# A change to a kernel

A Trainium2 kernel in raw Bass. Each change is traced through the code before it is run; then its result is given, and at the end why.

## The inputs

From the reference program:

~~~python
D_MODEL = 1024
BATCH = 1
SEQ = 256
DEPTH = 1
ATT_HEADS = 8
ATT_KV_HEADS = 2
ATT_HEAD_DIM = 64
ATT_GROUP = ATT_HEADS // ATT_KV_HEADS
WINDOW = 128
ATT_BLOCK = 128
RET_HEADS = 4
RET_KEY_DIM = 128
RET_VAL_DIM = 256
RET_CHUNK = 128
D_FF = -(-8 * D_MODEL // (3 * 256)) * 256
EPS = 1e-6
ATT_Q_W = ATT_HEADS * ATT_HEAD_DIM
ATT_KV_W = ATT_KV_HEADS * ATT_HEAD_DIM
RET_QK_W = RET_HEADS * RET_KEY_DIM
RET_V_W = RET_HEADS * RET_VAL_DIM
IN_WIDTHS = (ATT_Q_W, ATT_KV_W, ATT_KV_W, RET_QK_W, RET_QK_W, RET_V_W, RET_V_W, D_MODEL, D_MODEL)
D_IN = sum(IN_WIDTHS)
CHUNK = 64
MIX_A_WIDTH = D_MODEL // 2
MIX_B_WIDTH = D_MODEL - MIX_A_WIDTH
A_GROUPS = 8
A_GROUP_DIM = MIX_A_WIDTH // A_GROUPS
A_BLOCK = 128
B_HEADS = 8
B_HEAD_DIM = MIX_B_WIDTH // B_HEADS
B_LEFT_CHUNKS = 8
B_BAND = (B_LEFT_CHUNKS + 1) * CHUNK
REL_CLIP = 128
PEER_HEADS = 8
PEER_NKEYS = 128
PEER_EXPERTS = PEER_NKEYS * PEER_NKEYS
PEER_QDIM = 256
PEER_HALF = PEER_QDIM // 2
PEER_TOPK = 16
def setup_inputs(seed=0):
    out = dict(first_inputs(seed))
    for name, value in second_inputs(seed + 1).items():
        if name != "x":
            out[name + "_2"] = value
    return out
def setup_inputs(seed=0):
    import zlib
    import numpy as np
    out = dict(_drawn_inputs(seed))
    spreads = {}
    factors = {'norm_mix': 3.041,
     'att_sinks': 9.862,
     'ret_gn_gain': 6.869,
     'norm_ffn': 3.694,
     'ln_mix_g_2': 3.991,
     'gmlp_norm_g_2': 20.04,
     'q_norm_g_2': 8.0,
     'k_norm_g_2': 8.0,
     'rel_bias_2': 22.477,
     'ln_ffn_g_2': 64.0,
     'gmlp_b_s_2': 3.485}
    for name, (base, spread) in spreads.items():
        noise = np.random.default_rng([zlib.crc32(name.encode()), seed]).standard_normal(out[name].shape)
        drawn = base * np.exp(spread * noise) if base else spread * noise
        out[name] = __import__('jax').numpy.asarray(drawn.astype(out[name].dtype))
    for name, factor in factors.items():
        out[name] = (out[name] * factor).astype(out[name].dtype)
    return out
~~~

## The kernel

This version passes the check below. Parts that the changes do not touch are left out, as marked.

~~~python
import math
from contextlib import ExitStack
import concourse.bass as bass
from concourse import mybir
def two_block_kernel(
    nc, x, x_t, w_in, att_sinks, w_att_o, w_ret_o, w_out, norm_ffn, w_gate, w_up, w_down,
    final_norm, seam_cols, w_in_2, gmlp_norm_g_2, gmlp_ws_t, rel_bias_2,
    w_out_2, ln_ffn_g_2, peer_w_query_2, peer_keys_t, peer_uv, out,
):
    f32, f32r, u32 = mybir.dt.float32, mybir.dt.float32r, mybir.dt.uint32
    ALU, ACT, AX = mybir.AluOpType, mybir.ActivationFunctionType, mybir.AxisListType
    ds = bass.ds
    P = 128
    S, D = x.shape[1], x.shape[2]
    TB = S // P
# ... lines 16 to 18 left out
    HEADS, KV_HEADS, HD = 8, 2, 64
# ... lines 20 to 23 left out
    HALF = D // 2
    NKEYS, TOPK, PEER_HEADS = 128, 16, 8
    HP = 2 * PEER_HEADS
    REL = rel_bias_2.shape[2]
    CHUNK = 512
# ... lines 29 to 38 left out
    def numbered(*groups):
        at, first = 0, {}
        for name, count in groups:
            first[name] = at
            at += count
        return first
# ... lines 45 to 52 left out
    MM = numbered(("s_att", 6), ("ret_s", 4), ("o_att", 2), ("ret_state", 2), ("ret_o", 4),
                  ("s_band", 6), ("o_band_0", 1), ("gate", 2), ("o_band_1", 1), ("first_s", 1), ("second_s", 1), ("s_0_1", 1),
                  ("s_1", 2), ("s_2", 2), ("s_3", 2))
# ... lines 56 to 65 left out
    FIRST_HEADS, LAST_HEADS = (0, 1, 4, 5), (2, 3, 6, 7)
    PROBS_AT = {(b, h0 + h): 4 * n + h * (b + 1) for n, (b, h0, hn) in enumerate(SCORE_JOBS) for h in range(hn)}
    G_RET, G_BS, G_Q, G_K, G_MIX, G_COLS = 0, 8, 16, 17, 18, 32
    SC_MIX, SC_AQ, SC_FFN, SC_FINAL, SC_IN2, SC_PEER, SC_COLS = 0, 2, 4, 6, 8, 10, 12
    SCALES = numbered(("norm1", 1), ("norm2", 2), ("final", 1), ("norm4", 2))
# ... lines 71 to 76 stand in the diff
        def sb(name, shape, dt=f32):
            return ctx.enter_context(nc.sbuf_tensor(name, shape, dt))
        def sem(name):
            return ctx.enter_context(nc.semaphore(name))
        RAW, BIG, ARENA = 4 * 2048, TB * IN1 + 512, 12288
        AT_RAW = 0
        AT_BIG = AT_RAW + RAW
        AT_ARENA = AT_BIG + BIG
        AT_SPARE = AT_ARENA + ARENA
        AT_LATE = AT_SPARE + 2 * D
        AT_W = AT_LATE + 4096
        AT_EXTRA = AT_W + 8192
        SLAB = AT_EXTRA + CHUNK
        slab_at = nc.sbuf_base + (-nc.sbuf_base) % 32
        ctx.enter_context(nc.sbuf_tensor("slab", [P, SLAB], f32))
        def at(name, offset, shape, dt=f32):
            return nc.alloc_sbuf_tensor_at(name, shape, dt, offset=slab_at + 4 * offset)
        x_sb = sb("x_sb", [P, TB, D])
        hT = [sb("hT_hi", [P, KD, S], f32r), sb("hT_lo", [P, KD, S], f32r)]
        gains_xT = sb("gains_xT", [P, G_COLS + TB * D])
        gains = gains_xT[:, 0:G_COLS]
        xn = gains_xT[:, G_COLS:G_COLS + TB * D].rearrange("p (b d) -> p b d", b=TB)
# ... lines 99 to 107 stand in the diff
        proj = at("proj", AT_BIG, [P, TB, IN1])
        proj2 = at("proj2", AT_BIG, [P, TB, IN2])
        ffn_row = at("ffn_row", AT_BIG + 2048, [P, D])
        rel_toep = at("rel_toep", AT_BIG + TB * IN2, [P, HEADS, 256])
        final_row = at("final_row", AT_BIG + 7168, [P, D])
        peer_row = at("peer_row", AT_BIG + 10240, [P, D])
        gate_row = at("gate_row", AT_BIG + 11264, [P, HALF])
        junk = at("junk", AT_ARENA, [P, 8, CHUNK])
        probs_of = [at("probs0", AT_ARENA, [P, HEADS, P])[:], at("probs1", AT_ARENA + 1024, [P, HEADS, 2 * P])[:]]
        probs_t = at("probs_t", AT_ARENA + 3072, [P, 24, P])
        qT = at("qT", AT_ARENA + 6144, [P, PAIRS, S])
        kT = at("kT", AT_ARENA + 8192, [P, S])
        ret_qk = at("ret_qk", AT_ARENA + 8704, [P, RH, 2, S])
        attT = [at("attT_hi", AT_ARENA + 10752, [P, 4, S], f32r), at("attT_lo", AT_ARENA, [P, 4, S], f32r)]
        ret_s = xn[:, 0, :].rearrange("p (h c i) -> p h c i", h=RH, c=TB)
        state = xn[:, 1, :].rearrange("p (h v) -> p h v", h=RH)
        ffT = [at("ffT_hi", AT_ARENA, [P, 22, S], f32r), at("ffT_lo", AT_ARENA + 22 * S, [P, 22, S], f32r)]
        ff_rows = xn[:, 0, :].rearrange("p (a b n) -> p a b n", a=2, b=TB)
        ff_silu = xn[:, 1, :].rearrange("p (a b n) -> p a b n", a=2, b=TB)
        kT2 = at("kT2", AT_ARENA + 8192, [P, PAIRS, S])
        sq = at("sq", AT_ARENA + 10240, [P, 2, TB, HALF])
        qp = at("qp", AT_ARENA, [P, TB, CHUNK])
        qpT = at("qpT", AT_ARENA + 1024, [P, 4, S])
        out2_split = [[at(f"out2_{name}{q}", place, [P, 1024], f32r) for q, place in enumerate(places)] for name, places in (
# ... lines 132 to 138 stand in the diff
        ident = sb("ident", [P, P])
        scales = sb("scales", [P, SC_COLS])
        xT = xn[:].rearrange("p a b -> p (a b)").rearrange("p (k t) -> p k t", k=KD)
        neg_dist = at("neg_dist", AT_LATE + 3072, [P, 2 * P])
        age = at("age", AT_LATE + 3328, [P, P])
# ... lines 144 to 166 left out
        T = AT_BIG + 8192
        tk_work = at("tk_work", T, [P, 2 * P])
# ... lines 169 to 186 left out
        g_exp, g_soft, hid, hid_g, wgt = [[at(f"{name}{i}", ROW + TOPK * (1 + 2 * n + i), [P, TOPK]) for i in range(2)]
                                          for n, name in enumerate(("g_exp", "g_soft", "hid", "hid_g", "wgt"))]
# ... lines 189 to 192 left out
        mmb = [ctx.enter_context(nc.psum_tensor(f"mmb{i}", [P, CHUNK], f32)) for i in range(2)]
# ... lines 194 to 214 left out
        mm_out = [sem("mm_out0"), sem("mm_out1")]
# ... lines 216 to 228 left out
        row_free, row_dotted = sem("row_free"), sem("row_dotted")
# ... lines 230 to 233 left out
        soft_ready, gelu_done, wgt_done, diag_ready = sem("soft_ready"), sem("gelu_done"), sem("wgt_done"), sem("diag_ready")
        out_ready, stored = sem("out_ready"), sem("stored")
        dve_held, pool_held = sem("dve_held"), sem("pool_held")
        dve_step, pool_step = sem("dve_step"), sem("pool_step")
        class Steps:
            def __init__(self, engine, own):
                self.engine, self.own, self.n = engine, own, 0
            def put(self, ins):
                ins.then_inc(self.own, 1)
                self.n = self.n + 1
            def settle(self):
                self.engine.wait_ge(self.own, self.n)
            def link(self, ins):
                self.put(ins)
                self.settle()
            def enter(self, i, per, first=0):
                self.before = self.n
                self.n = self.n + (i - first) * per if first else self.n + i * per
            def leave(self, trips, per):
                self.n = self.before + trips * per
# ... lines 254 to 258 left out
        block = ctx.enter_context(nc.Block())
        def landed(c):
            ffn_so_far = len([k for k in range(C_FF, C_DOWN) if k % 2 == c % 2 and k <= c])
            return 16 * (c // 2 + 1) + 16 * ffn_so_far
        def query_raw(n, q, cols):
# ... lines 264 to 270 stand in the diff
                return w_split[0][:, q, i * CHUNK:(i + 1) * CHUNK].rearrange("p (k n) -> p k n", k=2)
# ... lines 272 to 279 stand in the diff
        ALL_SQUARES = SQUARES["norm4"] + 4
        IN2_COLS = [D, D + CHUNK, HALF, 2 * D, 0]
        @block.sync
        def _(sp):
# ... lines 284 to 297 left out
            def half_free(c, half):
                if not (isinstance(c, int) and c < 2):
                    sp.wait_ge(lo_ready, (c - 2) * 4 + (2 * half + 2))
            def load(c, par, w, at, k_tiles=KD, width=CHUNK, halves=range(2)):
                kh = k_tiles // 2
                for half in halves:
                    half_free(c, half)
                    sp.dma_start(raw[:, par, half, 0:kh * width].rearrange("p (k n) -> p k n", k=kh),
                                 w.rearrange("(k p) n -> p k n", p=P)[:, half * kh:(half + 1) * kh, ds(at, width)]).then_inc(w_landed[par][half], 16)
            def load_ff(c, par, at):
                for half in range(2):
                    half_free(c, half)
                    dst = raw[:, par, half, :].rearrange("p (k n) -> p k n", k=KD // 2)
                    for off, w in ((0, w_gate[0]), (256, w_up[0])):
                        sp.dma_start(dst[:, :, off:off + 256], w.rearrange("(k p) n -> p k n", p=P)[:, half * 4:half * 4 + 4, ds(at, 256)]
                                     ).then_inc(w_landed[par][half], 16)
            def load_down(c, par, kk):
                for half in range(2):
                    half_free(c, half)
                    sp.dma_start(raw[:, par, half, 0:D].unsqueeze(1),
                                 w_down[0].rearrange("(k p) n -> p k n", p=P)[:, ds(kk + half, 1), :]).then_inc(w_landed[par][half], 16)
# ... lines 319 to 323 left out
            with sp.Fori(0, 5) as i:
# ... lines 325 to 362 left out
            sp.wait_ge(mm_filled, MM["o_band_1"] + 1)
# ... lines 364 to 366 left out
            sp.dma_start(out[0, 0:P, :], xn[:, 0, :]).then_inc(stored, 16)
            for i, n in enumerate((1, 0)):
                sp.wait_ge(out_ready, i + 2)
                sp.dma_start(out[0, P:2 * P, n * CHUNK:(n + 1) * CHUNK], xn[:, 1, n * CHUNK:(n + 1) * CHUNK]).then_inc(stored, 16)
            sp.wait_ge(stored, 16 * 3)
        @block.gpsimd
        def _(pool):
# ... lines 374 to 414 left out
            for k in range(TOPK):
                pool.wait_ge(row_free, k + 1)
                if k == 0:
                    pool.wait_ge(mm_filled, MM["o_band_1"] + 1)
# ... lines 419 to 432 left out
            with pool.Fori(0, PEER_HEADS - 1) as i:
                for j in range(2):
                    pool.wait_ge(expert_ready, i * 2 + (j + 4))
                    for k in range(TOPK):
                        pool.wait_ge(row_free, i * (2 * TOPK) + ((j + 1) * TOPK + k + 1))
                        pool.sem_inc(pool_held, 1)
# ... lines 439 to 449 left out
        def _(act):
            nc.scalar.preload_act_table(ACT.Sqrt)
            def hi(prev, par, landed_at, n=1024, quarters=range(4)):
                for q in quarters:
# ... lines 454 to 459 left out
                    nc.scalar.activation(w_split[0][:, q, 0:n], raw[:, par, q // 2, (q % 2) * n:(q % 2 + 1) * n], ACT.Copy).then_inc(hi_ready, 1)
# ... lines 461 to 490 left out
            def softmax_exp(first, b, heads=range(HEADS)):
                act.wait_ge(max_ready, first + b + 1)
# ... lines 493 to 495 left out
            def tr_out_copy(n, dst, rows=P, scale=1.0, tiles=4):
                act.wait_ge(tr_filled, n + 1)
                nc.scalar.activation(dst, trb[n % 2][0:rows, :].rearrange("p (k t) -> p k t", k=tiles), ACT.Copy, scale=scale).then_inc(tr_out[n % 2], 1)
            def mm_out_copy(n, dst):
                act.wait_ge(mm_filled, n + 1)
                nc.scalar.activation(dst, mmb[n % 2][:], ACT.Copy).then_inc(mm_out[n % 2], 1)
            def hi_columns(name, jobs=range(4), dst=hT[0], gain=None):
                for n in jobs:
# ... lines 504 to 506 left out
                    if gain is None:
                        nc.scalar.activation(dst[:, 4 * half:4 * half + 4, b * P:(b + 1) * P],
                                             trb[t % 2][:].rearrange("p (k t) -> p k t", k=4), ACT.Copy).then_inc(tr_hi, 1)
# ... lines 510 to 514 left out
            def values_hi(b):
# ... lines 516 to 518 left out
                nc.scalar.activation(hT[0][:, 4:8, b * P:(b + 1) * P], mmb[m % 2][:].rearrange("p (k t) -> p k t", k=4), ACT.Copy).then_inc(tr_hi, 1)
            def one_hi_columns(name, half, b):
                t = TR[name]
                act.wait_ge(tr_filled, t + 1)
                nc.scalar.activation(hT[0][:, 4 * half:4 * half + 4, b * P:(b + 1) * P], trb[t % 2][:].rearrange("p (k t) -> p k t", k=4),
                                     ACT.Copy).then_inc(tr_hi, 1)
# ... lines 525 to 535 left out
            for q in range(4):
                if q < 3:
                    act.wait_ge(xt_landed[q], 16)
                for k in (2 * q, 2 * q + 1):
                    nc.scalar.activation(hT[0][:, k, :], xT[:, k, :], ACT.Copy, scale=gains[:, G_MIX + k:G_MIX + k + 1]).then_inc(xt_hi, 1)
                for k in (2 * q, 2 * q + 1):
                    act.wait_ge(first_landed[k], 16)
                    nc.scalar.activation(first_part_of(w_split[0], k), first_raw(k), ACT.Copy).then_inc(first_k_hi, 1)
# ... lines 544 to 587 left out
            for b in range(TB):
# ... lines 589 to 591 left out
                nc.scalar.activation(attT[0][:, :, b * P:(b + 1) * P], mmb[m % 2][:].rearrange("p (k t) -> p k t", k=4), ACT.Copy).then_inc(tr_hi, 1)
# ... lines 593 to 621 left out
            def ff_gate(c, par):
                for b in range(TB):
                    act.wait_ge(g_filled[b], c + 1)
                    nc.scalar.activation(ff_silu[:, par, b, :], gemm[2 * par + b][:, 0:256], ACT.Silu,
                                         scale=scales[:, SC_FFN + b:SC_FFN + b + 1]).then_inc(ff_silu_ready, 1)
            def ff_hi(f, par):
                p = (TR["ff"] + par) % 2
                act.wait_ge(tr_filled, f + (TR["ff"] + 1))
                nc.scalar.activation(ffT[0][:, ds(f * 2, 2), :].rearrange("p k t -> p (k t)"), trb[p][:], ACT.Copy).then_inc(tr_hi, 1)
# ... lines 631 to 653 left out
            for q in range(4):
                if q % 2 == 0:
                    act.wait_ge(w_landed[last % 2][q // 2], landed(last))
                nc.scalar.activation(w_split[0][:, q, CHUNK:2 * CHUNK], raw[:, last % 2, q // 2, (q % 2) * CHUNK:(q % 2 + 1) * CHUNK], ACT.Copy).then_inc(hi_ready, 1)
            def in2_hi(n, **kw):
                hi_at(C_IN2 + n, **kw)
            def squares_of(b, half, at, ready, count):
                act.wait_ge(ready, count)
                nc.scalar.activation(junk[:, at + 2 * b + half, :], x_sb[:, b, half * CHUNK:(half + 1) * CHUNK], ACT.Square,
                                     scale=D ** -0.5, accum_out=ss[:, at + 2 * b + half:at + 2 * b + half + 1]).then_inc(squared, 1)
# ... lines 664 to 707 left out
            for b in range(TB):
                act.wait_ge(g_free[b], (C_IN2 + 2) // 2 + 1)
                nc.scalar.activation(xn[:, b, 0:HALF], proj2[:, b, HALF:D], ACT.Square, accum_out=ss[:, b:b + 1]).then_inc(squared, 1)
# ... lines 711 to 718 left out
            def probs_columns(jobs):
                for n in jobs:
                    tr_out_copy(P_BAND[n], probs_t[:, 4 * n:4 * n + 4, :])
            def gmlp_u(b):
                tile_out(C_IN2 + 4, 0, b, proj2[:, b, 0:HALF], ACT.Gelu_apprx_tanh, scale=scales[:, SC_IN2 + b:SC_IN2 + b + 1])
            def out2_hi(quarters):
                for q in quarters:
                    act.wait_ge(w_landed[1][q // 2], landed(C_OUT2))
                    nc.scalar.activation(out2_split[0][q][:], raw[:, 1, q // 2, (q % 2) * 1024:(q % 2 + 1) * 1024], ACT.Copy).then_inc(out2_hi_ready, 1)
            def out2_main_hi(q):
                hi(C_OUT2 - 1, 0, landed(C_OUT2 + 1), quarters=(q,))
            def first_hi(quarters):
                for q in quarters:
                    act.wait_ge(w_landed[1][q // 2], landed(C_QUERY))
                    nc.scalar.activation(first_split[0][q][:], query_raw(0, q, FIRST_COLS), ACT.Copy).then_inc(first_hi_ready, 1)
            def query_hi(n, quarters):
                for q in quarters:
# ... lines 736 to 745 left out
                    nc.scalar.activation(query_main(0, n, q), query_raw(n, q, QUERY_COLS[n]), ACT.Copy).then_inc(hi_ready, 1)
            out2_hi((0, 1))
            probs_columns((0, 1))
            softmax_exp(2, 1, FIRST_HEADS)
            for n in (4, 5):
                act.wait_ge(mm_out[(MM["s_band"] + n) % 2], (MM["s_band"] + n) // 2 + 1)
            out2_hi((2,))
            values_hi(0)
            softmax_exp(2, 1, LAST_HEADS)
            nc.scalar.preload_act_table(ACT.Gelu_apprx_tanh)
# ... lines 756 to 764 stand in the diff
            nc.scalar.preload_act_table(ACT.Sqrt)
            out2_main_hi(3)
            first_hi((0, 1))
            one_hi_columns("mixed_01", 0, 1)
            residual_in(C_OUT2, 0)
# ... lines 770 to 777 left out
            def query_scale(b):
                return scales[:, SC_PEER + b:SC_PEER + b + 1]
            def first_query():
                scaled("norm4", 1)
                act.wait_ge(g_filled[0], FILLED_FIRST)
                nc.scalar.activation(first_row[:], gemm[2][:, 0:HEAD_Q], ACT.Copy, scale=query_scale(0)).then_inc(g_free[2], 1)
                t = TR["first_q"]
                act.wait_ge(tr_filled, t + 1)
                nc.scalar.activation(first_t[:], trb[t % 2][:, 0:2 * P].rearrange("p (k t) -> p k t", k=2), ACT.Copy).then_inc(tr_out[t % 2], 1)
            def second_out():
                act.wait_ge(g_filled[0], FILLED_SECOND)
                nc.scalar.activation(qp[:, 0, HEAD_Q:CHUNK], gemm[2][:, HEAD_Q:CHUNK], ACT.Copy, scale=query_scale(0)).then_inc(g_free[2], 1)
            def second_columns():
                t = TR["second_q"]
                act.wait_ge(tr_filled, t + 1)
                nc.scalar.activation(qpT[:, 2:4, 0:P], trb[t % 2][:, 0:2 * P].rearrange("p (k t) -> p k t", k=2), ACT.Copy).then_inc(tr_out[t % 2], 1)
# ... lines 794 to 800 stand in the diff
                nc.scalar.activation(qp[:, b, :], gemm[2 + b][:], ACT.Copy, scale=query_scale(b)).then_inc(g_free[2 + b], 1)
            def query_turn(n, b):
                return TR["q_0_1"] if n == 0 else TR[f"q_{n}"] + b
            def query_score(n, b):
                return MM["s_0_1"] if n == 0 else MM[f"s_{n}"] + b
# ... lines 806 to 812 stand in the diff
                nc.scalar.activation(g_exp[par][:], best[par][:], ACT.Exp, bias=neg_best[par][:], accum_out=g_sum[par][:]).then_inc(gexp_done, 1)
            first_query()
            query_hi(0, range(4))
            residual_in(C_OUT2 + 1, 1)
# ... lines 817 to 822 left out
            root_of("norm4", 1)
            second_out()
            nc.scalar.preload_act_table(ACT.Exp)
            second_columns()
# ... lines 827 to 840 stand in the diff
                    act.wait_ge(row_free, n * TOPK + (RING + k - 3))
                    nc.scalar.activation(diag[k % 4][:], ident[:], ACT.Copy, scale=wgt[par][:, k:k + 1]).then_inc(diag_ready, 1)
                    if k in after:
                        after[k]()
            def split(n, q):
                return lambda: query_hi(n, (q,))
            def taken(n, b):
                return lambda: queries_out(n, b)
            def turned(n, b):
# ... lines 850 to 870 stand in the diff
            V = nc.vector
            V.memset(warm[:], 0.0).then_inc(warm_made, 1)
            def lo(prev, par, n=1024, quarters=range(4)):
                for q in quarters:
# ... lines 875 to 879 left out
            def lo_columns(name, jobs=range(4), gain=None):
                for n in jobs:
# ... lines 882 to 887 left out
                    else:
                        for k in range(4):
                            g = gain + 4 * half + k
                            ins = V.scalar_tensor_tensor(out=hT[1][:, 4 * half + k, b * P:(b + 1) * P], in0=trb[t % 2][:, k * P:(k + 1) * P],
# ... lines 892 to 903 left out
            def inverse_root(at, width, job, dst=None, done=None):
                dve.wait_ge(sd_ready, job + 1)
                r, t, v = rstd[:, at:at + width], newton[:, at:at + width], var[:, at:at + width]
                me.link(V.reciprocal(r, sd[:, at:at + width]))
                if width == 1:
                    me.link(V.tensor_scalar(t, r, r, v, ALU.mult, ALU.mult))
                else:
                    me.link(V.tensor_tensor(t, r, r, ALU.mult))
                    me.link(V.tensor_tensor(t, t, v, ALU.mult))
                me.link(V.tensor_scalar(t, t, -0.5, 1.5, ALU.mult, ALU.add))
                ins = V.tensor_tensor(r if dst is None else dst, r, t, ALU.mult)
                if done is None:
                    me.link(ins)
# ... lines 917 to 924 left out
            def gained(b, half, row):
                cols = slice(half * CHUNK, (half + 1) * CHUNK)
                V.tensor_tensor(xn[:, b, cols], x_sb[:, b, cols], row[:, cols], ALU.mult).then_inc(normed, 1)
            for q in range(4):
# ... lines 929 to 932 left out
                for k in (2 * q, 2 * q + 1):
                    dve.wait_ge(first_k_hi, k + 1)
                    ins = V.tensor_tensor(first_part_of(w_split[1], k), first_raw(k), first_part_of(w_split[0], k).bitcast(f32), ALU.subtract)
# ... lines 936 to 940 left out
            V.tensor_scalar(scales[:, SC_AQ:SC_AQ + TB], scales[:, SC_MIX:SC_MIX + TB], HD_SCALE, None, ALU.mult).then_inc(scale_ready, 1)
# ... lines 942 to 964 left out
            def alibi_scores(jobs):
                for n in jobs:
# ... lines 967 to 969 left out
                    for h in range(hn):
                        ins = V.scalar_tensor_tensor(out=probs_of[b][:, h0 + h, :], in0=neg_dist[:, 2 * P - w:2 * P], scalar=slopes[h0 + h],
# ... lines 972 to 974 left out
                        else:
                            ins.then_inc(mm_out[m % 2], 1)
            def row_max(b, jobs_out):
                for p in range(2):
                    dve.wait_ge(mm_out[p], (MM["s_att"] + jobs_out) // 2)
# ... lines 980 to 988 left out
            for b in range(TB):
                ins = V.tensor_tensor(sink_e[:, b, :], sinks[:], mx[:, b, :], ALU.subtract)
# ... lines 991 to 1012 left out
            for h in range(RH):
# ... lines 1014 to 1017 left out
                for c in range(TB):
                    ins = V.scalar_tensor_tensor(out=ret_s[:, h, c, :], in0=mmb[m % 2][:, c * P:(c + 1) * P], scalar=RET_SCALE,
# ... lines 1020 to 1022 left out
                ins.then_inc(mm_out[m % 2], 1)
                q2 = ret_qk[:, h, 0, P:2 * P]
                V.tensor_tensor(q2, q2, decay_q[:, h, :], ALU.mult).then_inc(ret_qd_ready, 1)
            for b in range(TB):
# ... lines 1027 to 1029 left out
                V.tensor_tensor(attT[1][:, :, b * P:(b + 1) * P], mmb[m % 2][:].rearrange("p (k t) -> p k t", k=4),
                                attT[0][:, :, b * P:(b + 1) * P].bitcast(f32), ALU.subtract).then_inc(mm_out[m % 2], 1)
            lo_at(8, quarters=(2, 3))
            for h in range(RH):
# ... lines 1034 to 1039 left out
                V.tensor_copy(proj[:, :, RVO + h * RV:RVO + (h + 1) * RV], mmb[m % 2][:].rearrange("p (c v) -> p c v", c=TB)).then_inc(mm_out[m % 2], 1)
# ... lines 1041 to 1048 left out
            for p in range(2):
                dve.wait_ge(mm_out[p], (MM["ret_o"] + RH) // 2)
# ... lines 1051 to 1086 left out
            def residual(c, n, tiles=range(TB), scale=None, ready=None):
                p = c % 2
                for b in tiles:
                    dve.wait_ge(g_filled[b], c + 1 if ready is None else ready)
                    xs = x_sb[:, b, n * CHUNK:(n + 1) * CHUNK]
                    if scale is None:
                        ins = V.tensor_tensor(xs, gemm[2 * p + b][:], xs, ALU.add)
                    else:
                        ins = V.scalar_tensor_tensor(out=xs, in0=xs, scalar=scales[:, scale + b:scale + b + 1], in1=gemm[2 * p + b][:], op0=ALU.mult, op1=ALU.add)
# ... lines 1096 to 1124 left out
            def ff_lo(f, par):
                p = (TR["ff"] + par) % 2
                dve.wait_ge(tr_hi, f + (SPLIT["ff"] + 1))
                V.tensor_tensor(ffT[1][:, ds(f * 2, 2), :].rearrange("p k t -> p (k t)"), trb[p][:],
                                ffT[0][:, ds(f * 2, 2), :].rearrange("p k t -> p (k t)").bitcast(f32), ALU.subtract).then_inc(tr_out[p], 1)
# ... lines 1130 to 1182 left out
            first, v, s2 = scales[:, SC_FINAL:SC_FINAL + TB], var[:, 2:2 + TB], newton[:, 4:4 + TB]
# ... lines 1184 to 1192 left out
            V.tensor_tensor(scales[:, SC_IN2:SC_IN2 + TB], s2, first, ALU.mult).then_inc(scale_ready, 1)
# ... lines 1194 to 1211 left out
            def band_scores(jobs):
                for n in jobs:
# ... lines 1214 to 1216 left out
                    for h in range(hn):
# ... lines 1218 to 1222 left out
                        else:
                            ins.then_inc(mm_out[m % 2], 1)
            def band_max(b, jobs_out):
                for p in range(2):
                    dve.wait_ge(mm_out[p], (MM["s_band"] + jobs_out) // 2)
# ... lines 1228 to 1249 left out
            def values_lo(b):
# ... lines 1251 to 1253 left out
                V.tensor_tensor(hT[1][:, 4:8, cols], mmb[m % 2][:].rearrange("p (k t) -> p k t", k=4), hT[0][:, 4:8, cols].bitcast(f32),
                                ALU.subtract).then_inc(mm_out[m % 2], 1)
            def gate_out(n):
                m = MM["gate"] + n
                dve.wait_ge(mm_filled, MM["gate"] + 2)
                for b in range(TB):
                    ins = V.tensor_tensor(proj2[:, b, HALF + 4 * n * HD:HALF + 4 * (n + 1) * HD].rearrange("p (g c) -> p g c", g=4),
# ... lines 1261 to 1264 left out
                    else:
                        ins.then_inc(mm_out[m % 2], 1)
            def gated(b):
                for n in range(2):
                    dve.wait_ge(mm_out[(MM["gate"] + n) % 2], (MM["gate"] + n) // 2 + 1)
                dve.wait_ge(g_free[b], (C_IN2 + 4) // 2 + 1)
                V.tensor_tensor(proj2[:, b, 0:HALF], proj2[:, b, 0:HALF], proj2[:, b, HALF:D], ALU.mult).then_inc(gated_ready, 1)
# ... lines 1272 to 1283 left out
            def out2_row(b, half):
                c = C_OUT2 + half
                residual(c, half, (b,), scale=SC_FINAL, ready=None if b == 0 else RIGHT_FILLED if half else LEFT_FILLED)
                dve.wait_ge(g_free[2 * (c % 2) + b], c // 2 + 1)
                gained(b, half, peer_row)
            def peer_scale(b):
                inverse_root(b, 1, RS["norm4"] + b, dst=scales[:, SC_PEER + b:SC_PEER + b + 1], done=scale_ready)
# ... lines 1291 to 1303 left out
            for b in range(TB):
                V.scalar_tensor_tensor(out=proj2[:, b, HALF:D], in0=proj2[:, b, HALF:D], scalar=rstd[:, b:b + 1], in1=gate_row[:],
# ... lines 1306 to 1310 left out
            gate_out(0)
            gate_out(1)
            gated(0)
            out2_lo((1, 2, 3))
# ... lines 1315 to 1322 stand in the diff
            one_lo_columns("mixed_01", 0, 1)
            one_lo_columns("norm4_00", 0, 0)
            first_lo((2, 3))
            out2_row(0, 1)
# ... lines 1327 to 1330 left out
            dve.sem_inc(row_free, RING)
            def settled():
                me.settle()
                dve.sem_inc(dve_held, 1)
            def selection(n, par, scores=()):
                halves = [slice(a * P, (a + 1) * P) for a in range(2)]
                hits = [hit[:], cand_rest[:].rearrange("p (i j) -> p i j", i=TOPK)]
                def tops(eight, values):
                    settled()
                    for a in range(2):
                        me.put(V.max(tk_top[:, a, 8 * eight:8 * eight + 8], values[:, halves[a]]))
# ... lines 1342 to 1349 stand in the diff
                    for a in range(2):
                        me.put(V.max_index(tk_ix[:, a, 0:8], tk_top[:, a, 0:8], tk_work[:, halves[a]]))
                        me.put(V.match_replace(tk_rest[:, halves[a]], tk_top[:, a, 0:8], tk_work[:, halves[a]], -3.0e38))
                def second_numbers():
# ... lines 1354 to 1376 left out
                def experts():
                    settled()
                    me.link(V.tensor_copy(pos_f[:], pos_ij[:]))
# ... lines 1380 to 1382 left out
                    me.settle()
                    for a in range(2):
                        me.put(V.tensor_tensor(hits[a], hits[a], tk_ixf[:, a, :].unsqueeze(1).to_broadcast([P, TOPK, TOPK]), ALU.mult))
                    me.settle()
                    for a in range(2):
                        me.put(V.tensor_reduce(picked[:, a, :], hits[a], axis=AX.X, op=ALU.add))
                    me.settle()
                    me.link(V.scalar_tensor_tensor(out=eidx_f[:], in0=picked[:, 0, :], scalar=float(NKEYS), in1=picked[:, 1, :], op0=ALU.mult, op1=ALU.add))
                    V.tensor_copy(expert[par][:], eidx_f[:]).then_inc(expert_ready, 1)
                return (first_tops, first_numbers, lambda: tops(1, tk_rest), second_numbers, first_best, first_places, second_best, second_places, experts)
            def experts_of(par, lo, hi, side=TOPK):
                r, w, c = slice(lo, hi), hi - lo, slice(0, side)
# ... lines 1395 to 1397 left out
                me.link(V.tensor_scalar(pos_ij[:, 1, r], pos[:, r], side - 1, None, ALU.bitwise_and))
                me.link(V.tensor_copy(pos_f[:, :, r], pos_ij[:, :, r]))
# ... lines 1400 to 1404 left out
            first_scores = mmb[MM["first_s"] % 2][:, 0:2 * P]
            def both_halves(eight):
# ... lines 1407 to 1409 left out
                me.settle()
                dve.sem_inc(dve_held, 1)
                for a in range(2):
                    me.put(V.max(tk_top[:, a, cols], values[:, halves[a]]))
                me.settle()
                dve.sem_inc(dve_held, 1)
# ... lines 1416 to 1422 left out
            def first_eight():
                me.settle()
                me.put(V.tensor_copy(tk_ixf[:, :, 0:EIGHT], tk_ix[:, :, 0:EIGHT]))
                me.put(sums(corner, EIGHT))
                me.settle()
                dve.sem_inc(dve_held, 1)
                me.put(V.max(best[0][:, 0:EIGHT], corner))
                me.put(V.scalar_tensor_tensor(out=eidx_f[:, 0:1], in0=tk_ixf[:, 0, 0:1], scalar=float(NKEYS), in1=tk_ixf[:, 1, 0:1], op0=ALU.mult, op1=ALU.add))
                me.settle()
                V.tensor_copy(expert[0][:, 0:1], eidx_f[:, 0:1]).then_inc(expert_ready, 1)
                dve.sem_inc(dve_held, 1)
                me.link(V.max_index(pos[:, 0:EIGHT], best[0][:, 0:EIGHT], corner))
                experts_of(0, 1, EIGHT, side=EIGHT)
            def without_first_eight():
                dve.sem_inc(dve_held, 1)
                me.put(V.match_replace(corner_rest, best[0][:, 0:EIGHT], corner, -3.0e38))
                me.put(V.match_replace(tk_rest[:, 0:P], tk_top[:, 0, 0:EIGHT], first_scores[:, 0:P], -3.0e38))
                me.settle()
                V.match_replace(tk_rest[:, P:2 * P], tk_top[:, 1, 0:EIGHT], first_scores[:, P:2 * P], -3.0e38).then_inc(mm_out[MM["first_s"] % 2], 1)
                dve.wait_ge(mm_out[MM["first_s"] % 2], MM["first_s"] // 2 + 1)
            def whole_grid():
                both_halves(1)
                me.settle()
                me.put(V.tensor_copy(tk_ixf[:, :, EIGHT:TOPK], tk_ix[:, :, EIGHT:TOPK]))
                me.link(sums(cand[:], TOPK))
                me.put(V.tensor_copy(cand[:].rearrange("p (i j) -> p i j", i=TOPK)[:, 0:EIGHT, 0:EIGHT], corner_rest.rearrange("p (i j) -> p i j", i=EIGHT)))
            def second_eight():
                me.settle()
                dve.sem_inc(dve_held, 1)
                me.put(V.max(best[0][:, EIGHT:TOPK], cand[:]))
                me.settle()
# ... lines 1454 to 1475 stand in the diff
                        query_lo(*after[k])
                    if k in then:
                        then[k]()
            def first_tile_out():
                dve.wait_ge(row_free, RING + ROWS)
                for n in range(2):
                    cols = slice(n * CHUNK, (n + 1) * CHUNK)
                    ins = V.tensor_tensor(xn[:, 0, cols], gemm[n][:], x_sb[:, 0, cols], ALU.add)
# ... lines 1484 to 1486 left out
            def last_tile_out():
                right = x_sb[:, 1, CHUNK:D]
                def weighed(k):
                    dve.wait_ge(wgt_done, (TB * PEER_HEADS - 1) * TOPK + k + 1)
                    dve.wait_ge(v_landed[k - APART], 16)
                    return dict(in0=uv_ring[k % RING][:, D + CHUNK:2 * D], scalar=wgt[1][:, k:k + 1], in1=right, op0=ALU.mult, op1=ALU.add)
                me.link(V.scalar_tensor_tensor(out=right, **weighed(APART)))
                dve.wait_ge(row_free, RING + 2 * ROWS - 2)
                me.link(V.tensor_tensor(right, gemm[3][:], right, ALU.add))
                V.scalar_tensor_tensor(out=xn[:, 1, CHUNK:D], **weighed(APART + 1)).then_inc(out_ready, 1)
                dve.wait_ge(half_added, 1)
                V.tensor_tensor(xn[:, 1, 0:CHUNK], gemm[2][:], x_sb[:, 1, 0:CHUNK], ALU.add).then_inc(out_ready, 1)
            def scored(m):
                return [(m % 2, m // 2 + 1)]
# ... lines 1501 to 1534 stand in the diff
            def tr_bank(n):
                if n >= 2:
                    pe.wait_ge(tr_out[n % 2], n // 2)
                return trb[n % 2]
            def mm_bank(n):
                if n >= 2:
                    pe.wait_ge(mm_out[n % 2], n // 2)
                return mmb[n % 2]
            def tr_ready(n):
                pe.wait_ge(tr_out[n % 2], n // 2 + 1)
            def mm_ready(n):
                pe.wait_ge(mm_out[n % 2], n // 2 + 1)
            def turn(n, sources, rows=P):
                bank = tr_bank(n)
                for i, src in enumerate(sources):
                    last = nc.tensor.transpose(bank[0:rows, i * P:i * P + src.shape[0]], src, ident[0:src.shape[0], 0:src.shape[0]])
                last.then_inc(tr_filled, 1)
            def three(bank, act_k, w, b, first, last):
                cols = slice(b * P, (b + 1) * P)
                nc.tensor.matmul(bank, act_k[0][:, cols], w[0], start=first, stop=False)
# ... lines 1555 to 1561 left out
            def product(c, par, free_at, lhs=hT, k_tiles=KD, width=CHUNK, before={}, ready=None, by_tile=False):
                per = k_tiles // 4
                for q, b in [(q, b) for b in range(TB) for q in range(4)] if by_tile else [(q, b) for q in range(4) for b in range(TB)]:
# ... lines 1565 to 1570 left out
                    if q == 0 and not (isinstance(free_at, int) and free_at == 0):
# ... lines 1572 to 1579 left out
            def columns(name, source, jobs):
                for n in jobs:
                    half, b = job_of(name, n)
                    rows = source(n, half, b)
                    turn(TR[name] + n, [rows[:, i * P:(i + 1) * P] for i in range(4)])
# ... lines 1585 to 1589 left out
            def norm_columns(name, b):
                def rows(n, half, b):
# ... lines 1592 to 1594 left out
            def seam_columns(b, halves=range(2)):
                def rows(n, half, b):
# ... lines 1597 to 1622 left out
            def scores(name, keys, jobs=range(6)):
                for n in jobs[::2]:
                    b, h0, hn = SCORE_JOBS[n]
                    banks, w = [mm_bank(MM[name] + n + g) for g in range(2)], (b + 1) * P
                    for h in range(hn):
                        for g in range(2):
                            rows = slice(g * HD, (g + 1) * HD)
# ... lines 1630 to 1650 left out
            def turn_probs(p_name, first, jobs=range(6)):
                for n in jobs:
                    b, h0, hn = SCORE_JOBS[n]
                    if n in (0, 2):
                        pe.wait_ge(probs_ready, first + b + 1)
# ... lines 1656 to 1922 left out
            def add_rows(b, i, begin=False, end=False, after={}, first=0, rows=TOPK, at=0):
                for k in range(first, first + rows):
                    pe.wait_ge(diag_ready, i * rows + (b * ROWS + (k + 1 if rows == TOPK else at + k - first + 1)))
# ... lines 1926 to 1939 left out
            def turned(n, b):
                return lambda: turn_query(n, b)
            def scored(n, b):
                return lambda: score_query(n, b)
# ... lines 1944 to 1989 left out
~~~

## The check

Each version is built for the chip and then run in the instruction-level simulator with its race detector on. The run must end, and the outputs must be finite and agree with the reference within bounds. A version can fail by a data race, a semaphore race, a deadlock, NaN or inf, wrong values, a read of memory that it has not written, or a refusal by the build. The simulator fills memory that was never written with NaN and refuses most reads of bytes that still belong to an earlier tile.

## Change 1, to the kernel above

~~~diff
--- before.py
+++ after.py
@@ -71,6 +71,7 @@
     RING = 8
     ROWS = PEER_HEADS * TOPK
     APART = TOPK - 2
+    PLAIN_HEADS = 4
     WARM = 11
     ctx = ExitStack()
     with ctx:
@@ -99,9 +100,10 @@
         w_both = at("w_both", AT_W, [P, 2, 4, 1024], f32r)
         w_split = [w_both[:, i] for i in range(2)]
         last_at = (AT_BIG + 2048, AT_BIG + 3072, AT_BIG + 4096, AT_ARENA + 5632)
-        last_raw = [at(f"last_raw{q}", place, [P, 2, CHUNK]) for q, place in enumerate(last_at)]
+        last_raw = [at(f"last_raw{q}", place, [P, 2, 2048 if q == 3 else CHUNK])[:, :, 0:CHUNK] for q, place in enumerate(last_at)]
         raw = at("raw", AT_RAW, [P, 2, 2, 2048])
         query_hi_at = at("query_hi", AT_RAW + 4096, [P, 4, 2, CHUNK], f32r)
+        row_of_tile = at("row_of_tile", AT_RAW, [P, D])
         late_raw = at("late_raw", AT_LATE, [P, 4, 2, CHUNK])
         uv_at = [AT_BIG, AT_W + 4096, AT_W + 6144, AT_BIG + 6144, AT_ARENA + 8192, AT_SPARE, AT_BIG + 10240, AT_ARENA + 2048]
         uv_ring = [at(f"uv_ring{i}", uv_at[i], [P, 2 * D]) for i in range(RING)]
@@ -132,7 +134,7 @@
             ("hi", (AT_BIG + 7168, AT_SPARE, AT_BIG + 5120, AT_BIG + 6144)),
             ("lo", (AT_ARENA + 8192, AT_ARENA + 9216, AT_ARENA, AT_SPARE + 1024)))]
         first_split = [[at(f"first_{name}{q}", place, [P, 2, HEAD_Q], f32r) for q, place in enumerate(places)] for name, places in (
-            ("hi", (AT_EXTRA, AT_ARENA + 6656, AT_ARENA + 7168, AT_ARENA + 7680)),
+            ("hi", (AT_ARENA + 6144, AT_ARENA + 6656, AT_ARENA + 7168, AT_EXTRA)),
             ("lo", (AT_ARENA + 3072, AT_ARENA + 3584, AT_BIG + 11264, AT_BIG + 11776)))]
         keys_t = at("keys_t", AT_ARENA + 10240, [P, HP, P])
         peer_sc = at("peer_sc", AT_ARENA + 4096, [P, TB * PEER_HEADS, 2 * P])
@@ -264,7 +266,7 @@
             if n == 2:
                 return late_raw[:, q]
             if n == 3:
-                return last_raw[q][:]
+                return last_raw[q]
             return raw[:, (C_QUERY + n) % 2, q // 2, (q % 2) * 1024:(q % 2 + 1) * 1024].rearrange("p (k n) -> p k n", k=2)[:, :, cols]
         def query_main(i, n, q):
             if n == 0:
@@ -272,8 +274,6 @@
             return w_split[0][:, q, :].rearrange("p (k n) -> p k n", k=2) if i else query_hi_at[:, q]
         FIRST_COLS = slice(0, HEAD_Q)
         QUERY_COLS = [slice(HEAD_Q, CHUNK)] + 3 * [slice(0, CHUNK)]
-        def score_at(b, head):
-            return head if b else head + 2 if head >= 6 else 10 + head
         def job_of(name, n):
             return (n % 2, n // 2) if name in NORM else (n // 2, n % 2)
         SQUARES = numbered(("norm1", 4), ("norm2", 4), ("final", 8), ("gate", 2), ("norm4", 4))
@@ -756,9 +756,9 @@
             gmlp_u(0)
             probs_columns((2, 3))
             out2_hi((3,))
+            probs_columns((4, 5))
             out2_main_hi(0)
             out2_main_hi(1)
-            probs_columns((4, 5))
             one_hi_columns("mixed_00", 0, 0)
             out2_main_hi(2)
             gmlp_u(1)
@@ -794,7 +794,7 @@
             def second_scores():
                 m = MM["second_s"]
                 act.wait_ge(mm_filled, m + 1)
-                nc.scalar.activation(peer_sc[:, score_at(0, 1), :], mmb[m % 2][:, 0:2 * P], ACT.Copy).then_inc(mm_out[m % 2], 1)
+                nc.scalar.activation(peer_sc[:, 1, :], mmb[m % 2][:, 0:2 * P], ACT.Copy).then_inc(mm_out[m % 2], 1)
             def queries_out(n, b):
                 scaled("norm4", b + 1)
                 act.wait_ge(g_filled[b], FILLED_SECOND + n)
@@ -806,7 +806,7 @@
             def query_columns(n, b):
                 tr_out_copy(query_turn(n, b), qpT[:, :, b * P:(b + 1) * P])
             def scores_out(n, b):
-                at = score_at(b, 2 * n)
+                at = PEER_HEADS * b + 2 * n
                 mm_out_copy(query_score(n, b), peer_sc[:, at:at + 2, :].rearrange("p n k -> p (n k)"))
             def best_exp(n, par):
                 act.wait_ge(best_ready, n + 1)
@@ -827,14 +827,14 @@
             best_exp(0, 0)
             nc.scalar.preload_act_table(ACT.Gelu_apprx_tanh)
             second_scores()
-            def weigh(n, par, b, exp_next=True, after={}):
+            def weigh(n, par, scaled_rows=True, exp_next=True, after={}):
                 act.wait_ge(soft_ready, n + 1)
                 for k in range(TOPK):
                     if k == TOPK - 2 and exp_next:
                         best_exp(n + 1, 1 - par)
                     act.wait_ge(row_dotted, n * TOPK + (k + 1))
                     nc.scalar.activation(hid_g[par][:, k:k + 1], hid[par][:, k:k + 1], ACT.Gelu_apprx_tanh,
-                                         scale=scales[:, SC_PEER + b:SC_PEER + b + 1]).then_inc(gelu_done, 1)
+                                         scale=1.0 if scaled_rows else query_scale(0)).then_inc(gelu_done, 1)
                     act.wait_ge(gelu_done, n * TOPK + (k + 1))
                     nc.scalar.activation(wgt[par][:, k:k + 1], hid_g[par][:, k:k + 1], ACT.Copy, scale=g_soft[par][:, k:k + 1]).then_inc(wgt_done, 1)
                     act.wait_ge(wgt_done, n * TOPK + (k + 1))
@@ -850,21 +850,19 @@
                 return lambda: query_columns(n, b)
             def scored(n, b):
                 return lambda: scores_out(n, b)
-            weigh(0, 0, 0, after={0: split(1, 0), 1: split(1, 1), 2: split(1, 2), 4: split(1, 3), 5: taken(0, 1), 7: turned(0, 1), 9: scored(0, 1),
+            weigh(0, 0, scaled_rows=False, after={0: split(1, 0), 1: split(1, 1), 2: split(1, 2), 4: split(1, 3), 5: taken(0, 1), 7: turned(0, 1), 9: scored(0, 1),
                                15: taken(1, 0)})
-            weigh(1, 1, 0, after={1: turned(1, 0), 2: scored(1, 0), 4: split(2, 0), 6: split(2, 1), 8: split(2, 2), 9: taken(1, 1), 10: split(2, 3),
+            weigh(1, 1, scaled_rows=False, after={1: turned(1, 0), 2: scored(1, 0), 4: split(2, 0), 6: split(2, 1), 8: split(2, 2), 9: taken(1, 1), 10: split(2, 3),
                                12: turned(1, 1), 14: scored(1, 1)})
-            weigh(2, 0, 0, after={5: taken(2, 0), 8: turned(2, 0), 10: scored(2, 0), 13: split(3, 0)})
-            weigh(3, 1, 0, after={0: split(3, 1), 3: split(3, 2), 4: taken(2, 1), 5: split(3, 3), 8: turned(2, 1), 10: scored(2, 1)})
-            weigh(4, 0, 0, after={4: taken(3, 0), 7: turned(3, 0), 9: scored(3, 0)})
-            weigh(5, 1, 0, after={5: taken(3, 1), 8: turned(3, 1), 10: scored(3, 1)})
-            for n in range(6, PEER_HEADS):
-                weigh(n, n % 2, 0)
-            weigh(PEER_HEADS, 0, 1)
-            with act.Fori(0, 3) as i:
-                for par in range(2):
-                    weigh(i * 2 + (PEER_HEADS + 1 + par), 1 - par, 1)
-            weigh(TB * PEER_HEADS - 1, 1, 1, exp_next=False)
+            weigh(2, 0, scaled_rows=False, after={5: taken(2, 0), 8: turned(2, 0), 10: scored(2, 0), 13: split(3, 0)})
+            weigh(3, 1, scaled_rows=False, after={0: split(3, 1), 3: split(3, 2), 4: taken(2, 1), 5: split(3, 3), 8: turned(2, 1), 10: scored(2, 1)})
+            weigh(4, 0, after={4: taken(3, 0), 7: turned(3, 0), 9: scored(3, 0)})
+            weigh(5, 1, after={5: taken(3, 1), 8: turned(3, 1), 10: scored(3, 1)})
+            weigh(6, 0)
+            with act.Fori(3, PEER_HEADS - 1) as i:
+                weigh(i * 2 + 1, 1)
+                weigh(i * 2 + 2, 0)
+            weigh(TB * PEER_HEADS - 1, 1, exp_next=False)
         @block.vector
         def _(dve):
             me = Steps(dve, dve_step)
@@ -1315,8 +1313,8 @@
             one_lo_columns("mixed_00", 0, 0)
             out2_main_lo(0)
             out2_main_lo(1)
+            gated(1)
             out2_main_lo(2)
-            gated(1)
             out2_main_lo(3)
             first_lo((0, 1))
             out2_row(0, 0)
@@ -1342,8 +1340,8 @@
                 def first_tops():
                     for bank, count in scores:
                         dve.wait_ge(mm_out[bank], count)
-                    at = score_at(0, n) if isinstance(n, int) and n < PEER_HEADS else n - PEER_HEADS
-                    me.put(V.tensor_copy(tk_work[:], peer_sc[:, ds(at, 1), :].rearrange("p a k -> p (a k)")))
+                        dve.sem_inc(dve_held, 1)
+                    me.put(V.tensor_copy(tk_work[:], peer_sc[:, ds(n, 1), :].rearrange("p a k -> p (a k)")))
                     tops(0, tk_work)
                 def first_numbers():
                     settled()
@@ -1454,22 +1452,22 @@
                 V.tensor_scalar(neg_best[0][:], best[0][:, 0:1], -1.0, None, ALU.mult).then_inc(best_ready, 1)
                 dve.sem_inc(dve_held, 1)
                 me.link(V.max_index(pos[:, EIGHT:TOPK], best[0][:, EIGHT:TOPK], cand[:]))
-            def dots(n, par, b, rows):
+            def dots(n, par, source, rows):
                 for k in rows:
                     dve.wait_ge(row_landed[k % RING], n * 32 + 16 * (k // RING + 1))
                     u_row = uv_ring[k % RING][:, 0:D]
-                    V.tensor_tensor_reduce(out=u_row, in0=u_row, in1=xn[:, b, :], scale=1.0, scalar=0.0, op0=ALU.mult,
+                    V.tensor_tensor_reduce(out=u_row, in0=u_row, in1=source, scale=1.0, scalar=0.0, op0=ALU.mult,
                                            op1=ALU.add, accum_out=hid[par][:, k:k + 1]).then_inc(row_dotted, 1)
             def soft(n, par):
                 dve.wait_ge(gexp_done, n + 1)
                 me.link(V.reciprocal(g_inv[:], g_sum[par][:]))
                 V.tensor_scalar(g_soft[par][:], g_exp[par][:], g_inv[:], None, ALU.mult).then_inc(soft_ready, 1)
-            def expert_head(n, par, b, scores=(), next_head=True, first_at=0, after={}, then={}, begun=0):
+            def expert_head(n, par, source, scores=(), next_head=True, first_at=0, after={}, then={}, begun=0):
                 if not begun:
                     soft(n, par)
                 pieces = selection(n + 1, 1 - par, scores) if next_head else ()
                 for k in range(begun, TOPK):
-                    dots(n, par, b, (k,))
+                    dots(n, par, source, (k,))
                     if 0 <= k - first_at < len(pieces):
                         pieces[k - first_at]()
                     if k in after:
@@ -1501,34 +1499,41 @@
             dve.wait_ge(mm_filled, MM["first_s"] + 1)
             both_halves(0)
             first_eight()
-            without_first_eight()
             out2_row(1, 1)
             for q in range(4):
                 query_lo(0, q)
             one_lo_columns("norm4_11", 1, 1)
+            without_first_eight()
+            out2_row(1, 0)
             whole_grid()
-            out2_row(1, 0)
-            second_eight()
             variance("norm4", 1)
             one_lo_columns("norm4_01", 0, 1)
-            dots(0, 0, 0, (0,))
+            second_eight()
+            dots(0, 0, xn[:, 0, :], (0,))
             soft(0, 0)
             experts_of(0, 8, TOPK)
-            late_scores = {0: scored(MM["second_s"]), 1: scored(MM["s_1"]), 3: scored(MM["s_2"]), 5: scored(MM["s_3"]), 7: scored(MM["s_3"] + 1)}
+            late_scores = {0: scored(MM["second_s"]), 1: scored(MM["s_1"]), 3: scored(MM["s_2"])}
             remainders = {0: {4 + 2 * q: (1, q) for q in range(4)}, 1: {9 + 2 * q: (2, q) for q in range(4)}, 3: {9 + 2 * q: (3, q) for q in range(4)}}
-            for n in range(PEER_HEADS):
+            for n in range(PLAIN_HEADS):
                 steps = me.n
-                expert_head(n, n % 2, 0, scores=late_scores.get(n, ()), first_at=(1, 2)[n] if n < 2 else 0, after=remainders.get(n, {}),
+                expert_head(n, n % 2, xn[:, 0, :], scores=late_scores.get(n, ()), first_at=(1, 2)[n] if n < 2 else 0, after=remainders.get(n, {}),
                             then={} if n else {1: lambda: peer_scale(1)}, begun=0 if n else 1)
             PER = me.n - steps
-            with dve.Fori(0, 3) as i:
-                me.enter(i, 2 * PER)
-                for par in range(2):
-                    expert_head(i * 2 + (PEER_HEADS + par), par, 1)
-            me.leave(3, 2 * PER)
+            for b in range(TB):
+                me.put(V.tensor_scalar(xn[:, b, :], xn[:, b, :], scales[:, SC_PEER + b:SC_PEER + b + 1], None, ALU.mult))
+            me.settle()
+            PAIR = 1 + 2 * PER
+            with dve.Fori(PLAIN_HEADS // 2, PEER_HEADS - 1) as i:
+                me.enter(i, PAIR, first=PLAIN_HEADS // 2)
+                dve.wait_ge(row_dotted, i * (2 * TOPK))
+                dve.sem_inc(dve_held, 1)
+                me.link(V.tensor_copy(row_of_tile[:], xn[:, ds((i >> 2) & 1, 1), :].rearrange("p b d -> p (b d)")))
+                expert_head(i * 2, 0, row_of_tile[:])
+                expert_head(i * 2 + 1, 1, row_of_tile[:], scores=scored(MM["s_3"]) + [((MM["s_3"] + 1) % 2, ((i + 1) >> 2) + (MM["s_3"] + 1) // 2)])
+            me.leave(PEER_HEADS - 1 - PLAIN_HEADS // 2, PAIR)
             first_tile_out()
-            expert_head(14, 0, 1)
-            expert_head(15, 1, 1, next_head=False)
+            expert_head(14, 0, row_of_tile[:])
+            expert_head(15, 1, row_of_tile[:], next_head=False)
             last_tile_out()
         @block.tensor
         def _(pe):
~~~

### Trace

1. The diff, in order.
- `PLAIN_HEADS = 4` is new.
- `last_raw3` becomes a strided view: ARENA+5632..6144 and ARENA+7680..8192.
- `row_of_tile` is new, at AT_RAW, 1024 floats.
- `first_hi` quarter 0 goes to ARENA+6144 and quarter 3 to AT_EXTRA.
- `query_raw` returns `last_raw[q]`.
- `score_at` is gone; `peer_sc` slots become 8*b + head.
- On ACT, `probs_columns((4, 5))` moves up.
- `weigh` takes its Gelu scale from `scaled_rows`, and its loops are recut.
- On DVE, `gated(1)` moves up, and `first_tops` gets a `sem_inc` per wait and slot `n`.
- `dots` takes `source`, and the start of tile 1 is reordered.
- Both tiles of `xn` are scaled in place after head 3.
- One loop then covers heads 4 to 13, through `row_of_tile`.

2. Does the new score layout overwrite live data? `peer_sc` covers ARENA+4096..8192, with 256 floats per slot. Tile 0 heads 6,7 are slots 6,7 = 5632..6144. Tile 1 heads 6,7 are slots 14,15 = 7680..8192. These are exactly the two pieces of `last_raw3`, whose splits run before the s_3 products. Slots 8 to 13 lie over `first_hi` quarters 0 to 2. The first of them written, s_0_1, follows `g_filled[1] >= FILLED_SECOND`, the finished tile 1 query product. Slot 1 is 4352..4608 and touches neither weight buffer. No overlap is live in the printed lines. The load of `last_raw` is left out.

3. Are `first_hi` and `last_raw3` disjoint? `first_hi` uses 6144, 6656 and 7168, each 512 long, plus AT_EXTRA. `last_raw3` uses 5632..6144 and 7680..8192. They are disjoint. The full `[P, 2, 2048]` allocation ends at ARENA+9728, inside the slab, and the view touches only two pieces of it.

4. ACT and DVE moves near `out2`. `probs_columns((4, 5))` waits for `tr_filled` of band turns that precede the `mixed_00` turn, which ACT takes in the same order as before. `gated(1)` needs `g_free[1]` from `gmlp_u(1)`. ACT reaches that after `out2_main_hi(2)`, and nothing printed makes that wait for `out2_main_lo(2)`. No cycle shows, although the PE order is left out.

5. Tile 1's reordered start. `without_first_eight` now releases mm bank 0 later. The next user of that bank is s_0_1 (m = 30), which ACT takes in `weigh(0)`. The DVE pieces between (`out2_row(1, 1)`, `query_lo`, `norm4_11`) do not need m = 30. `second_eight` starts with `me.settle()`, and its `best_ready` is consumed only in `best_exp(0, 0)`, after `second_columns`. This order holds together.

6. Score waits. The groups add up to s_2 = 33,34 and s_3 = 35,36. `scored(35)` is bank 1, count 18. The added pair is bank 0, count ((i+1)>>2)+18. At i=2 that is 18, met by m = 34; head 5 selects 6 and needs only m = 35. At i=3 it is 19, so m = 36 is done before selection 8. At i=6 it is still 19. The slots selected are 5 to 14 in the loop, then 15.

7. Gelu scale and trips. `weigh` 0 to 3 use `query_scale(0)`, and their dots read unscaled `xn`. From 4 on the scale is 1.0 and the rows are scaled. The ACT loop runs i=3..6, giving 7,8 up to 13,14, then 15. The DVE loop runs i=2..6, giving 4,5 up to 12,13. The tile `(i >> 2) & 1` is 0,0,1,1,1, so heads 4 to 7 use tile 0 and 8 to 13 use tile 1. The last copy leaves tile 1 for heads 14 and 15.

8. Step counts. `PER` is now measured on head 3, which contains `query_lo(3, q)`. Its body is left out; a split normally signals `lo_ready`. `PAIR = 1 + 2 * PER` counts the linked copy. `enter` adds (i-2)*PAIR and `leave` adds 5*PAIR. These agree if `query_lo` puts no step.

9. Is `scales[:, SC_PEER + b]` visible to DVE when it scales the rows? `peer_scale` signals `scale_ready`. ACT waits for it in `queries_out(0, 1)` before it releases m = 31, and DVE waits for m = 31 in head 1. That orders the write before the read.

10. Are the old readers of `xn` finished when it is scaled? PE's turns of tile 1 are covered by the `norm4` column splits. The last reader is DVE's own `dots(3, 1, xn[:, 0, :], (15,))`. It increments only `row_dotted`. The nine selection pieces end at k=8, and the remainder at k=15 is `query_lo(3, 3)`, whose printed callers wait for `hi_ready`, not for this dot. Next comes `me.put(V.tensor_scalar(xn[:, b, :], xn[:, b, :], ...))` with no wait on `row_dotted`. `me.settle()` comes only after the two writes.

11. Correction to step 10: at k=15 `query_lo` runs after `dots`, so its instruction lies between them. It still carries no wait on `row_dotted` >= 64. ACT split quarter 3 at its k=5 of head 3, so `hi_ready` does not imply the dot finished.

12. Could DVE's queue order be enough? The Trainium skill's VectorE page says that the drain between operations is not a data-visibility fence, but the stale cases measured there are reads after writes. It does not say that a write after a read is unsafe. The kernel treats the same pattern as needing a wait: before overwriting `row_of_tile`, which earlier dots read, the loop has `dve.wait_ge(row_dotted, i * (2 * TOPK))`. At i=2 that wait is for 64, exactly the missing guard, but it comes after `xn` has been rewritten. Tile 0's scaling is therefore unordered with the last plain dot by any semaphore.

13. `row_of_tile` itself sits over raw parity 0. Its last printed readers are the splits of queries 0 and 1, finished before head 4. Later trips are guarded by the `row_dotted` wait, and the copy is linked before use.

14. Weighing up: layout, counts, scales and trip ranges agree. The one open place is the in-place scaling of `xn[:, 0, :]` straight after head 3's last dot, which semaphores do not order. The forecast is a race report there, with real doubt whether a same-engine write after read is counted.

Verdict before the run: it fails with a data race (chance of passing: 46 in 100).

### Result

The version passed the check. It also gave the right result on a Trainium2 chip.

## Why change 1 passed

A near version failed with a data race:

~~~text
RaceCondition: Single-core race (core 0)
WRITE(row_of_tile_56) without proper synchronization with prior op READ(row_of_tile_56) which is DVE instruction #967, but this WRITE is only synchronized with DVE instructions through #953.
Prior Instruction I-4764 : DVE TENSOR_TENSOR_REDUCE wait:S[row_landed7]>=R[DVE_tmp_4719] out=[dt.float32@uv_ring7_65_set:[[2048, 128], [1, 1024]], dt.float32@hid1_147_set+15:[[16, 128], [1, 1]]] in=[dt.float32@uv_ring7_65_set:[[2048, 128], [1, 1024]], dt.float32@row_of_tile_56_set:[[1024, 128], [1, 1024]], 0, 1] isa_opcode=174 verify=True op_name=TENSOR_TENSOR_REDUCE rd1_en=True subdim=0 shape=CustomDveShape.TTSS imm2=0.0 row=2 perf_max=0 stateful=False 
[cut]
~~~

From that version to this one:

~~~diff
--- before.py
+++ after.py
@@ -1526,4 +1526,6 @@
             with dve.Fori(PLAIN_HEADS // 2, PEER_HEADS - 1) as i:
                 me.enter(i, PAIR, first=PLAIN_HEADS // 2)
+                dve.wait_ge(row_dotted, i * (2 * TOPK))
+                dve.sem_inc(dve_held, 1)
                 me.link(V.tensor_copy(row_of_tile[:], xn[:, ds((i >> 2) & 1, 1), :].rearrange("p b d -> p (b d)")))
                 expert_head(i * 2, 0, row_of_tile[:])
~~~

The easiest place to break is `row_of_tile`. It is one buffer, read by 32 dots per trip and rewritten by the next trip's `V.tensor_copy(row_of_tile[:], ...)`. Each dot increments only `row_dotted`, and behind the last dots of a trip no `me.put` comes before the copy, so no `me.settle()` ahead of it covers them.

The line that holds it is `dve.wait_ge(row_dotted, i * (2 * TOPK))`: 64 at i=2 (heads 0 to 3), 96 at i=3 (head 5 done), 192 at i=6 (head 11 done).

The near version lacks that wait and the `dve.sem_inc(dve_held, 1)` after it. Its message names the pair: a WRITE of `row_of_tile` against the READ by DVE #967, a `TENSOR_TENSOR_REDUCE` on `uv_ring7` and `hid1` +15. That is row 15 of an odd head, the last dot of a trip. The write was synchronised only through #953. The message shows it: here the checker refuses a write after a read between two instructions of one engine, DVE.

The scaling of `xn` after head 3 passed too. `remainders[3]` puts `query_lo(3, 3)` at k=15, between the last dot and the first `tensor_scalar`. Its body is left out, so whether any wait orders the pair is not shown.

Scores also hold: the added pair asks bank 0 for 18 at i=2 and 19 from i=3, which m=36 gives before slots 14 and 15 are selected.

The trace in hindsight. Steps 10 to 12 led to the wrong forecast. Step 10 took `me.put(V.tensor_scalar(xn[:, b, :], xn[:, b, :], ...))` as following the last plain dot "with no wait on `row_dotted`". It also spoke of "printed callers" of `query_lo(3, 3)` that wait for `hi_ready`. Step 11 put that call in between, yet declared that it "still carries no wait". Neither its body nor such waits are printed. The forecast therefore rested on an assumption about that call, and nothing printed shows whether the assumption was wrong.

The printed code shows that the two places differ: the scaling reads the `xn[:, b, :]` that it overwrites, whereas the next trip's copy, after an odd head's last dot in the loop, does not read the `row_of_tile` that it overwrites. The wait stands exactly there.

Step 12 rightly found the guard and its 64, but used it as evidence against another buffer. Step 13 closed the real risk in one line, without running trips i=3 and i=6. It also counted the splits of query 0 as readers of raw parity 0, though `first_hi` waits for `w_landed[1]` with `landed(C_QUERY)`, which puts query 0 in parity 1 and only query 1 in parity 0. The counts in steps 6, 7 and 8 recount correctly.

To carry over. When a shared operand buffer is rewritten each loop trip, check that a wait or an explicit drain ahead of the rewrite covers the previous trip's last reader, even when both run on DVE. Do not carry that finding to another buffer across a call whose body is not seen.
